# A change to a kernel

A Trainium2 kernel in raw Bass. Each change is traced through the code before it is run; then its result is given, and at the end why.

## The inputs

From the reference program:

~~~python
D_MODEL = 1024
BATCH = 1
SEQ = 1024
DEPTH = 1
HEAD_DIM = 64
MIX_WIDTH = D_MODEL
A_WIDTH = D_MODEL // 4
A_HEADS = A_WIDTH // HEAD_DIM
A_DK = HEAD_DIM
A_DV = HEAD_DIM
B_WIDTH = D_MODEL // 2
B_BLOCKS = B_WIDTH // HEAD_DIM
B_CONV = 4
LRU_C = 8.0
C_WIDTH = MIX_WIDTH - A_WIDTH - B_WIDTH
C_HEADS = C_WIDTH // HEAD_DIM
C_DV = HEAD_DIM
C_DK = C_DV // 2
C_GATE_RANK = 16
C_GATE_NORM = 16.0
CHUNK = 64
D_FF = 2688
FFN_CONV = 3
EPS = 1e-6
F_FLOOR = 1e-20
IN_SIZES = (A_HEADS * A_DK, A_HEADS * A_DK, A_HEADS * A_DV, A_HEADS * A_DV,
            B_WIDTH, B_WIDTH,
            C_HEADS * C_DK, C_HEADS * C_DK, C_WIDTH, C_WIDTH, C_GATE_RANK)
IN_SPLITS = tuple(int(s) for s in np.cumsum(IN_SIZES)[:-1])
IN_COLS = int(sum(IN_SIZES))
DEPTH_2 = 2
D_MIX = D_MODEL
DIFF_HEADS = D_MIX // 256
DIFF_QK_DIM = HEAD_DIM
DIFF_V_DIM = 2 * HEAD_DIM
DSA_HEADS = D_MIX // 256
DSA_DIM = HEAD_DIM
IDX_HEADS = D_MIX // 128
IDX_DIM = HEAD_DIM
FOX_HEADS = D_MIX // 256
def setup_inputs(seed=0):
    out = dict(first_inputs(seed))
    for name, value in second_inputs(seed + 1).items():
        if name != "x":
            out[name + "_2"] = value
    return out
def setup_inputs(seed=0):
    import zlib
    import numpy as np
    out = dict(_drawn_inputs(seed))
    spreads = {}
    factors = {'hgrn_norm': 3.836,
     'rg_b_a': 6.26,
     'rg_b_x': 4.231,
     'gla_b_gate': 4.09,
     'gla_norm': 3.833,
     'b_f_2': 64.0,
     'lam_q1_2': 4.803,
     'lam_k1_2': 7.592,
     'lam_q2_2': 3.426,
     'lam_k2_2': 3.443,
     'g_subln_2': 22.646}
    for name, (base, spread) in spreads.items():
        noise = np.random.default_rng([zlib.crc32(name.encode()), seed]).standard_normal(out[name].shape)
        drawn = base * np.exp(spread * noise) if base else spread * noise
        out[name] = jnp.asarray(drawn.astype(out[name].dtype))
    for name, factor in factors.items():
        out[name] = (out[name] * factor).astype(out[name].dtype)
    return out
~~~

## The kernel

This version passes the check below. Parts that the changes do not touch are left out, as marked.

~~~python
import math
from contextlib import ExitStack
import numpy as np
import concourse.bass as bass
from concourse import mybir
FP32 = mybir.dt.float32
FP32R = mybir.dt.float32r
BF16 = mybir.dt.bfloat16
INT32 = mybir.dt.int32
ACT = mybir.ActivationFunctionType
ALU = mybir.AluOpType
AX = mybir.AxisListType
P = 128
S = 1024
D = 1024
NT = S // P
KT = D // P
HALF = 512
# ... lines 19 to 43 left out
FIRST_AT = CONST_AT["level"][0]
# ... lines 45 to 80 left out
class Kit:
    def __init__(self, nc, ctx):
        self.nc, self.ctx = nc, ctx
        self.psum = ctx.enter_context(nc.psum_tensor("psum", [P, 8, HALF], FP32))
# ... lines 85 to 97 left out
    def pair(self, n):
        return self.psum[:, 2 * n:2 * n + 2, :].rearrange("p b n -> p (b n)")
# ... lines 100 to 106 left out
    def wait(self, n=None):
# ... lines 108 to 115 left out
def norm_stage(kit, tag, X, XT, ident, gain, bias=None, eps=EPS, keep=False, rest=None,
# ... lines 117 to 121 left out
    gain_in, squares, stats, root, rows, turned, copied, parted, dve_own = (
        kit.sem(f"{tag}_{n}") for n in ("gain_in", "squares", "stats", "root", "rows", "turned", "copied",
                                        "parted", "dve_own"))
    with ExitStack() as mem:
# ... lines 126 to 135 left out
        with nc.Block() as block:
# ... lines 137 to 154 left out
            def _(act):
# ... lines 156 to 158 left out
                            act.wait_ge(x_in[t], 16)
                        act.activation(junk[:, :], X[:, t, :], ACT.Square,
                                       accum_out=sums[:, t:t + 1]).then_inc(squares, 1)
                        act.wait_ge(squares, t + 1)
                act.wait_ge(stats, NT + 1 if layer else 1)
                src = mv[:, :, 1] if layer else sums[:, :]
                act.activation(dev[:, :], src, ACT.Sqrt, scale=1.0 if layer else 1.0 / D,
                               bias=eps_col[:, :]).then_inc(root, 1)
                for t in range(NT):
                    act.wait_ge(turned, t + 1)
                    act.activation(XT[:, :, t * P:(t + 1) * P],
                                   kit.pair(t % 2).rearrange("p (k n) -> p k n", k=KT),
                                   ACT.Copy).then_inc(copied, 1)
            @block.vector
            def _(dve):
                own = Own(dve, dve_own)
                if layer:
                    for t in range(NT):
                        for n in range(2):
                            own(dve.bn_stats(bn[:, t, n, :], X[:, t, n * HALF:(n + 1) * HALF]))
                        own.wait()
                        dve.bn_aggr(mv[:, t, :], bn[:, t, :, :]).then_inc(stats, 1)
                dve.memset(eps_col[:, :], eps).then_inc(stats, 1)
                dve.wait_ge(root, 1)
                own.then(dve.reciprocal(inv[:, :], dev[:, :]))
                dve.wait_ge(gain_in, 32 if layer else 16)
                def norm(t):
                    out = X[:, t, :] if keep else H[:, t % 2, :]
                    if not keep and t >= 2:
                        dve.wait_ge(turned, t - 1)
                    if layer:
                        own.then(dve.tensor_scalar(out, X[:, t, :], mv[:, t, 0:1], inv[:, t:t + 1],
                                                   ALU.subtract, ALU.mult))
                        own.then(dve.tensor_tensor(out, out, G[:, :], ALU.mult))
                        dve.tensor_tensor(out, out, B[:, :], ALU.add).then_inc(rows, 1)
                    else:
                        dve.scalar_tensor_tensor(out, X[:, t, :], inv[:, t:t + 1], G[:, :],
                                                 ALU.mult, ALU.mult).then_inc(rows, 1)
                for t in range(NT + 1):
                    if t < NT:
                        norm(t)
                    if rest is not None and t:
                        at = slice((t - 1) * P, t * P)
                        dve.wait_ge(copied, t)
                        dve.tensor_tensor(rest[:, :, at], kit.pair((t - 1) % 2).rearrange("p (k n) -> p k n", k=KT),
                                          XT[:, :, at].bitcast(FP32), ALU.subtract).then_inc(parted, 1)
            @block.tensor
            def _(pe):
                for t in range(NT):
                    src = X[:, t, :] if keep else H[:, t % 2, :]
                    pe.wait_ge(rows, t + 1)
                    if t >= 2:
                        pe.wait_ge(copied if rest is None else parted, t - 1)
                    for k in range(KT):
# ... lines 213 to 218 stand in the diff
    return pe.matmul(out, a2, b1, start=False, stop=stop)
class Wide:
    def __init__(self, width, take):
        self.width, self.take = width, take
class Unit:
    def __init__(self, width, by, take, store=None):
        self.width, self.by, self.take, self.store = width, by, take, store
def product_stage(kit, tag, XT, rest, items, units, slots=8, rope=None, place=None, rot_place=None, beside=None,
                  wides=()):
    nc = kit.nc
    n_pairs = 3 if rope else 4
    w_in = [kit.sem(f"{tag}_w_in{s}") for s in range(slots)]
    products, taken_act, taken_dve, act_own, dve_own, scaled, swapped = (
        kit.sem(f"{tag}_{n}") for n in ("products", "taken_act", "taken_dve", "act_own", "dve_own",
                                        "scaled", "swapped"))
    split, rounded, bank_done, wide_taken = (kit.sem(f"{tag}_{n}") for n in ("split", "rounded", "bank_done",
                                                                             "wide_taken"))
    PARTS = 2
    stores = [u for u, unit in enumerate(units) if unit.store]
    stored = [kit.sem(f"{tag}_stored{s}") for s in range(2)] if stores else []
    by_act = [u for u, unit in enumerate(units) if unit.by == "act"]
    by_dve = [u for u, unit in enumerate(units) if unit.by != "act"]
    ropes = [u for u, unit in enumerate(units) if unit.by == "rope"]
    with ExitStack() as mem:
        W = sbuf(nc, mem, f"{tag}_W", [P, slots, 1024]) if place is None else place
        W1 = sbuf(nc, mem, f"{tag}_W1", [P, PARTS, 1024], FP32R)
        W2 = sbuf(nc, mem, f"{tag}_W2", [P, PARTS, 1024], FP32R)
        if rope:
            cos, sin, swap = rope
            rot = sbuf(nc, mem, f"{tag}_rot", [P, 2, S]) if rot_place is None else rot_place
            straight = sbuf(nc, mem, f"{tag}_straight", [P, 2, S])
        with nc.Block() as block:
            def wait_taken(eng, u):
                if units[u].by == "act":
                    eng.wait_ge(taken_act, by_act.index(u) + 1)
                elif units[u].by == "rope":
                    eng.wait_ge(scaled, ropes.index(u) + 1)
                else:
                    eng.wait_ge(taken_dve, [v for v in by_dve if units[v].by == "dve"].index(u) + 1)
            @block.sync
            def _(sp):
                for i, (src, width) in enumerate(items):
                    if i >= slots:
                        sp.wait_ge(split, i - slots + 1)
                    dst = W[:, i % slots, 0:width]
                    if len(src.shape) == 3:
                        dst = dst.rearrange("p (a n) -> p a n", a=src.shape[1])
# ... lines 266 to 271 stand in the diff
                        pe.wait_ge(taken_dve, n)
                    for c in range(2):
                        last = pe.matmul(kit.pair(3)[:, c * HALF:(c + 1) * HALF], swap,
                                         rot[:, n % 2, c * HALF:(c + 1) * HALF], start=True, stop=True)
                    last.then_inc(swapped, 1)
                for u, unit in enumerate(units):
                    pe.wait_ge(split, u + 1)
                    if u >= n_pairs:
                        wait_taken(pe, u - n_pairs)
                    out = kit.pair(u % n_pairs)
                    m = unit.width
                    w1, w2 = (a[:, u % PARTS, 0:KT * m].rearrange("p (k m) -> p k m", k=KT)
                              for a in (W1, W2))
                    for c in range(2):
                        at = slice(c * HALF, (c + 1) * HALF)
                        for k in range(KT):
                            last = three_products(pe, out[0:m, at], w1[:, k, :], w2[:, k, :], XT[:, k, at],
                                                  rest[:, k, at], k == 0, k == KT - 1)
                    last.then_inc(products, 1)
                    if u - 1 in ropes:
                        swap_halves(ropes.index(u - 1))
                if len(units) - 1 in ropes:
                    swap_halves(len(ropes) - 1)
                if wides:
                    for u in range(max(0, len(units) - n_pairs), len(units)):
                        wait_taken(pe, u)
                    if ropes:
                        pe.wait_ge(taken_dve, len(by_dve))
                for n, wide in enumerate(wides):
                    for k in range(KT):
                        i = len(units) + n * KT + k
                        pe.wait_ge(split, i + 1)
                        for t in range(NT):
                            if k == 0 and n:
                                pe.wait_ge(wide_taken, NT * (n - 1) + t + 1)
                            at = slice(t * P, (t + 1) * P)
                            last = three_products(pe, kit.psum[:, t, 0:wide.width], XT[:, k, at], rest[:, k, at],
                                                  W1[:, i % PARTS, 0:wide.width], W2[:, i % PARTS, 0:wide.width],
                                                  k == 0, k == KT - 1)
                            if k == KT - 1 and t < NT - 1:
                                last.then_inc(bank_done, 1)
                        last.then_inc(products, 1)
            @block.scalar
            def _(act):
                own = Own(act, act_own)
                for n, u in enumerate(by_act):
                    if beside:
                        beside.count_on_act(act, BISECTIONS * (n + 1) // len(by_act))
                    act.wait_ge(products, u + 1)
                    if u in stores and stores.index(u) >= 2:
                        n = stores.index(u)
                        act.wait_ge(stored[n % 2], 16 * (n // 2))
                    units[u].take(act, kit.pair(u % n_pairs), own).then_inc(taken_act, 1)
                    if u in stores:
                        act.wait_ge(taken_act, by_act.index(u) + 1)
# ... lines 327 to 348 left out
            def _(dve):
# ... lines 350 to 353 left out
                def add_partner(n, dst, split):
                    dve.wait_ge(swapped, n + 1)
                    if split is None:
                        dve.tensor_tensor(dst, dst, kit.pair(3), ALU.add).then_inc(taken_dve, 1)
                        return
                    for i, tile in enumerate(split):
                        half = slice(64 * i, 64 * i + 64)
                        last = dve.tensor_tensor(tile[half, :], dst[half, :], kit.pair(3)[half, :], ALU.add)
                    last.then_inc(taken_dve, 1)
                for u in by_dve:
                    dve.wait_ge(products, u + 1)
                    out = kit.pair(u % n_pairs)
# ... lines 366 to 393 left out
def rglru_stage(kit, BX, BG, XT, spare, d):
    nc = kit.nc
    NB = 4
    params, blocks, zeroed, ready, conv, gates, sig, decay, root, gelu, own_d, own_a, done = (
        kit.sem(f"lru_{n}") for n in ("params", "blocks", "zeroed", "ready", "conv", "gates", "sig", "decay",
                                      "root", "gelu", "own_d", "own_a", "done"))
    with ExitStack() as mem:
# ... lines 401 to 407 left out
        with nc.Block() as block:
# ... lines 409 to 424 left out
            def _(dve):
# ... lines 426 to 465 left out
                for j in range(NB):
                    dve.wait_ge(root, j + 1)
# ... lines 468 to 473 left out
            def _(pe):
                pe.wait_ge(blocks, 16 * 4)
                for j in range(NB):
                    pe.wait_ge(conv, j + 1)
                    for n in range(2):
                        if j >= 2:
                            pe.wait_ge(sig, 2 * (j - 2) + n + 1)
                        for c in range(2):
                            last = pe.matmul(kit.pair(2 * n + j % 2)[:, c * HALF:(c + 1) * HALF],
                                             W[:, n, j, :], XC[:, j, c * HALF:(c + 1) * HALF],
# ... lines 484 to 486 left out
            def _(act):
# ... lines 488 to 491 left out
                for j in range(NB):
                    for n, dst in enumerate((R, GI)):
                        act.wait_ge(gates, 2 * j + n + 1)
                        act.activation(dst[:, j, :], kit.pair(2 * n + j % 2), ACT.Sigmoid,
# ... lines 496 to 507 left out
                for j in range(NB):
                    act.wait_ge(ready, 4 + j)
                    act.activation(TH[:, j, :], TH[:, j, :], ACT.Sqrt).then_inc(root, 1)
def gate_prep_stage(kit, AF, AK, CLR, LF, spare, d):
# ... lines 512 to 514 left out
    with ExitStack() as mem:
# ... lines 516 to 519 left out
        with nc.Block() as block:
# ... lines 521 to 529 left out
            def _(pe):
                pe.wait_ge(params, 48)
                for c in range(2):
                    last = pe.matmul(kit.pair(0)[:, c * HALF:(c + 1) * HALF], UP[:, :],
                                     CLR[:, c * HALF:(c + 1) * HALF], start=True, stop=True)
                last.then_inc(low, 1)
            @block.scalar
            def _(act):
# ... lines 538 to 541 left out
                act.activation(E, kit.pair(0), ACT.Abs, bias=par[:, 2:3]).then_inc(own_a, 1)
# ... lines 543 to 551 left out
            def _(dve):
# ... lines 553 to 567 left out
                own.then(dve.tensor_scalar(Y, kit.pair(0), par[:, 2:3], 0.0, ALU.add, ALU.min))
# ... lines 569 to 574 left out
def gla_stage(kit, Q, K, LF, VA, VC, O, XT, X, spare, ident, level, heads, keep):
# ... lines 576 to 585 left out
    with ExitStack() as mem:
# ... lines 587 to 599 left out
        with nc.Block() as block:
# ... lines 601 to 607 left out
            def _(dve):
# ... lines 609 to 613 left out
                for p, (first, dk) in enumerate(PASS_ROWS):
# ... lines 615 to 661 left out
                    for c in range(NT):
# ... lines 663 to 666 left out
                        bank = kit.pair(step % 2)
# ... lines 668 to 696 left out
            def _(act):
                own = Own(act, own_a)
                for p in range(NP):
                    g = tile_of[p]
                    if p == 0 or tile_of[p - 1] != g:
# ... lines 702 to 713 left out
                        for c in range(2):
                            act.wait_ge(kt_done, 2 * g + c + 1)
                            act.activation(KLT[:, c * HALF:(c + 1) * HALF], kit.psum[:, 4 + c, :], ACT.Copy
# ... lines 717 to 722 left out
            def _(pe):
                def scores(p, c):
# ... lines 725 to 727 left out
                    bank = kit.pair(step % 2)
# ... lines 729 to 768 left out
def head_norm_stage(kit, tag, O, parts, heads, width, gains, eps, copies, ident, scale=None, silu=True, also=()):
    nc = kit.nc
    also_in = kit.sem(f"{tag}_also_in")
    gain_in, sq, root, gated, sums, rows, turned, copied, own_d = (
        kit.sem(f"{tag}_{n}") for n in ("gain_in", "sq", "root", "gated", "sums", "rows", "turned", "copied",
                                        "own_d"))
    W = heads * width
    with ExitStack() as mem:
# ... lines 777 to 780 left out
        with nc.Block() as block:
# ... lines 782 to 792 left out
            def _(act):
# ... lines 794 to 798 left out
                act.activation(ss, ss, ACT.Sqrt, scale=1.0 / width, bias=eps_col).then_inc(root, 1)
# ... lines 800 to 802 left out
                for t in range(NT):
                    act.wait_ge(turned, t + 1)
                    for n, (_, dst) in enumerate(copies):
                        ins = act.activation(dst[:, t * P:(t + 1) * P],
                                             kit.pair(t % 2)[:, n * P:(n + 1) * P], ACT.Copy)
                    ins.then_inc(copied, 1)
            @block.vector
            def _(dve):
                own = Own(dve, own_d)
                own(dve.memset(eps_col, eps))
                own.wait()
                dve.wait_ge(gain_in, 16 * len(gains))
                if scale is not None:
                    own.then(dve.tensor_scalar(G, G, scale, None, ALU.mult))
                for t in range(NT):
                    dve.wait_ge(sq, t + 1)
                    dve.tensor_reduce(ss[:, t, :], SQ[:, t % 2, :].rearrange("p (h w) -> p h w", h=heads),
                                      AX.X, ALU.add).then_inc(sums, 1)
                dve.wait_ge(root, 1)
                own.then(dve.reciprocal(ss, ss))
                if silu:
                    dve.wait_ge(gated, len(parts))
                for t in range(NT):
                    o = O[:, t, 0:W].rearrange("p (h w) -> p h w", h=heads)
                    own.then(dve.tensor_tensor(o, o, ss[:, t, :].unsqueeze(2).to_broadcast([P, heads, width]),
                                               ALU.mult))
                    own.then(dve.tensor_tensor(O[:, t, 0:W], O[:, t, 0:W], G, ALU.mult))
                    for n, (at, w, gate) in enumerate(parts):
                        ins = dve.tensor_tensor(O[:, t, at:at + w], O[:, t, at:at + w], gate[:, t, :], ALU.mult)
                    ins.then_inc(rows, 1)
            @block.tensor
            def _(pe):
                for t in range(NT):
                    pe.wait_ge(rows, t + 1)
                    if t >= 2:
                        pe.wait_ge(copied, t - 1)
                    for n, (c, _) in enumerate(copies):
                        last = pe.transpose(kit.pair(t % 2)[:, n * P:(n + 1) * P],
                                            O[:, t, c * P:(c + 1) * P], ident)
                    last.then_inc(turned, 1)
def residual_stage(kit, tag, tiles, w_view, X, alpha, chunk):
    nc = kit.nc
    K = len(tiles)
    n_chunks = D // chunk
    w_in = [kit.sem(f"{tag}_w_in{s}") for s in range(2)]
    products, added = kit.sem(f"{tag}_products"), kit.sem(f"{tag}_added")
    with ExitStack() as mem:
        W = sbuf(nc, mem, f"{tag}_W", [P, 2, K, chunk])
        with nc.Block() as block:
            @block.sync
            def _(sp):
                for c in range(n_chunks):
                    if c >= 2:
                        sp.wait_ge(products, NT * (c - 1))
                    sp.dma_start(W[:, c % 2, :, :], w_view[:, :, c * chunk:(c + 1) * chunk]
# ... lines 858 to 863 stand in the diff
                        n = c * NT + t
                        if n >= 8:
                            pe.wait_ge(added, n - 7)
                        for k in range(K):
                            last = pe.matmul(kit.psum[:, n % 8, 0:chunk], tiles[k][:, t * P:(t + 1) * P],
                                             W[:, c % 2, k, :], start=k == 0, stop=k == K - 1)
                        last.then_inc(products, 1)
            @block.vector
            def _(dve):
                for n in range(n_chunks * NT):
                    c, t = divmod(n, NT)
                    dve.wait_ge(products, n + 1)
                    x = X[:, t, c * chunk:(c + 1) * chunk]
                    dve.scalar_tensor_tensor(x, x, alpha, kit.psum[:, n % 8, 0:chunk], ALU.mult, ALU.add
                                             ).then_inc(added, 1)
def ffn_stage(kit, XT, REST, X, d):
    nc = kit.nc
    GROUP = 7
    GROUPS = FT // GROUP
    RAW, SLOTS = 4, 2
    ITEMS = 4 * GROUP
    w_in = [kit.sem(f"ffn_w_in{s}") for s in range(RAW)]
    begun = kit.sem("ffn_begun")
    params, padded, split, rounded, used, banks, gate_out, conv, gelu, val_out, parts, added, own_d = (
        kit.sem(f"ffn_{n}") for n in ("params", "padded", "split", "rounded", "used", "banks", "gate_out", "conv",
                                      "gelu", "val_out", "parts", "added", "own_d"))
    SPLIT_CREDIT, USED_CREDIT, CONV_CREDIT, PARTS_CREDIT, ADDED_CREDIT = RAW, SLOTS, 2, 2, 1
    BANKS = 2 * (NT - 1)
    def width(i):
        return KT * P if i < 2 * GROUP else HALF
    with ExitStack() as mem:
        W = sbuf(nc, mem, "ffn_W", [P, RAW, KT * P])
        W1 = sbuf(nc, mem, "ffn_W1", [P, SLOTS, KT * P], FP32R)
        W2 = sbuf(nc, mem, "ffn_W2", [P, SLOTS, KT * P], FP32R)
        PR1 = sbuf(nc, mem, "ffn_PR1", [P, GROUP, S], FP32R)
        PR2 = sbuf(nc, mem, "ffn_PR2", [P, GROUP, S], FP32R)
        par = sbuf(nc, mem, "ffn_par", [P, 4, GROUP])
        G = sbuf(nc, mem, "ffn_G", [P, 2, 2 + S])
        Y = sbuf(nc, mem, "ffn_Y", [P, 2, S])
        with nc.Block() as block:
            @block.sync
            def _(sp):
                with sp.Fori(0, GROUPS) as g:
                    sp.wait_ge(conv, GROUP * g + CONV_CREDIT)
                    sp.dma_start(par.rearrange("p n f -> p (n f)"), d["ffn_par"][g]).then_inc(params, 16)
                    for i in range(ITEMS):
                        sp.wait_ge(split, ITEMS * g + (i + 1))
                        if i < 2 * GROUP:
                            src = d["ffn_w_val" if i % 2 else "ffn_w_gate"][GROUP * g + i // 2]
                        else:
                            c, j = divmod(i - 2 * GROUP, GROUP)
                            src = d["ffn_w_down"][GROUP * g + j][:, c * HALF:(c + 1) * HALF]
                        sp.dma_start(W[:, i % RAW, 0:width(i)], src).then_inc(w_in[i % RAW], 16)
            @block.gpsimd
# ... lines 918 to 929 left out
            def _(pe):
                def wait_weights(g, i):
                    pe.wait_ge(split, ITEMS * g + (i + 1 + SPLIT_CREDIT))
                def product(g, i, pair):
                    wait_weights(g, i)
                    w1, w2 = (a[:, i % SLOTS, :].rearrange("p (k m) -> p k m", k=KT) for a in (W1, W2))
                    for c in range(2):
                        for k in range(KT):
                            at = slice(c * HALF, (c + 1) * HALF)
                            last = three_products(pe, kit.pair(pair)[:, at], w1[:, k, :], w2[:, k, :], XT[:, k, at],
# ... lines 940 to 942 left out
                with pe.Fori(0, GROUPS) as g:
# ... lines 944 to 953 left out
                    for c in range(2):
                        for j in range(GROUP):
# ... lines 956 to 959 left out
                            for n, t in enumerate((0, 1, 2, 3, 6, 7, 4, 5)):
# ... lines 961 to 965 left out
                                last = three_products(pe, kit.psum[:, t, :], PR1[:, j, at], PR2[:, j, at],
                                                      W1[:, i % SLOTS, 0:HALF], W2[:, i % SLOTS, 0:HALF],
# ... lines 968 to 972 left out
            def _(act):
# ... lines 974 to 977 left out
                with act.Fori(0, GROUPS) as g:
                    for j in range(GROUP):
                        act.wait_ge(used, ITEMS * g + (2 * j + 1 + USED_CREDIT))
                        act.wait_ge(conv, GROUP * g + (j - 1 + CONV_CREDIT + (j == 0)))
                        act.activation(G[:, j % 2, 2:2 + S], kit.pair(j % 2), ACT.Copy).then_inc(gate_out, 1)
# ... lines 983 to 986 left out
            def _(dve):
# ... lines 988 to 996 left out
                def finish(g, j, own):
# ... lines 998 to 1000 left out
                    dve.tensor_tensor(y, y, kit.pair(2 + j % 2), ALU.mult).then_inc(val_out, 1)
# ... lines 1002 to 1009 left out
                with dve.Fori(0, GROUPS) as g:
# ... lines 1011 to 1018 left out
                    for c in range(2):
                        for n, t in enumerate((0, 1, 2, 3, 6, 7, 4, 5)):
# ... lines 1021 to 1024 left out
                            x = X[:, t, c * HALF:(c + 1) * HALF]
                            dve.tensor_tensor(x, x, kit.psum[:, t, :], ALU.add).then_inc(added, 1)
def first_block(kit, ctx, residual, C, d):
# ... lines 1028 to 1036 left out
    with mix:
# ... lines 1038 to 1050 left out
        items += [(d["w_in_tok"][k * P:(k + 1) * P, c * HALF:(c + 1) * HALF], HALF)
# ... lines 1052 to 1058 left out
        wides = [Wide(HALF, lambda act, bank, t, dst=dst: act.activation(dst[:, t, :], bank, ACT.Copy))
# ... lines 1060 to 1102 left out
def index_stage(kit, IQ, IW, IS, AM, causal):
# ... lines 1104 to 1107 left out
    with ExitStack() as mem:
        R = sbuf(nc, mem, "ix_R", [P, SLOTS, S])
        with nc.Block() as block:
            @block.tensor
            def _(pe):
                for t in range(NT):
                    n = P * (t + 1)
                    for h in range(H):
# ... lines 1116 to 1118 left out
                        for c in range(0, n, HALF):
                            e = min(n, c + HALF)
                            last = pe.matmul(kit.pair(j % SLOTS)[:, c:e], IQ[:, h // 2, t * P:(t + 1) * P],
# ... lines 1122 to 1124 left out
            def _(act):
                for j in range(NT * H):
# ... lines 1127 to 1130 left out
                    act.activation(R[:, j % SLOTS, 0:n], kit.pair(j % SLOTS)[:, 0:n], ACT.Relu).then_inc(bent, 1)
# ... lines 1132 to 1234 left out
def attend_stage(kit, tag, heads, q, k, v, dv, O, out_at, ident, identb, mask, masked_all, decay=None,
# ... lines 1236 to 1246 left out
    scored, greatest, exped, ready, turned, taken_a, taken_v, summed, out, own_d = (
        kit.sem(f"{tag}_{n}") for n in ("scored", "greatest", "exped", "ready", "turned", "taken_a", "taken_v",
                                        "summed", "out", "own_d"))
    def groups_of(j):
        return [g for g, (jj, _, _) in enumerate(groups) if jj == j]
    with ExitStack() as mem:
# ... lines 1253 to 1257 left out
        with nc.Block() as block:
            @block.tensor
            def _(pe):
                def scores(j):
                    t, h = jobs[j]
                    n = P * (t + 1)
                    for m in range(maps):
# ... lines 1265 to 1267 left out
                        for c in range(0, n, HALF):
                            e = min(n, c + HALF)
                            dst = kit.pair(i % 2)
# ... lines 1271 to 1293 left out
                def weigh(j):
# ... lines 1295 to 1304 left out
                    last.then_inc(summed, 1)
# ... lines 1306 to 1312 left out
            def take_group(eng, g, sem, copy):
                j, b0, b1 = groups[g]
                eng.wait_ge(turned, g + 1)
                if j >= 2:
                    eng.wait_ge(summed, j - 1)
# ... lines 1318 to 1320 left out
            def _(act):
                for j in range(J + LAG):
                    if j < J:
# ... lines 1324 to 1326 left out
                        for m in range(maps):
                            i = j * maps + m
                            act.wait_ge(greatest, i + 1)
                            act.activation(PR[:, j % RING, m, 0:n], kit.pair(i % 2)[:, 0:n], ACT.Exp,
# ... lines 1331 to 1337 left out
            def _(dve):
                own = Own(dve, own_d)
                def maxima(j):
                    n = P * (jobs[j][0] + 1)
                    for m in range(maps):
                        i = j * maps + m
                        dve.wait_ge(scored, i + 1)
                        dve.tensor_reduce(nmax[:, j, m:m + 1], kit.pair(i % 2)[:, 0:n], AX.X, ALU.max,
# ... lines 1346 to 1357 left out
                def result(j):
                    t, h = jobs[j]
                    at = out_at + h * dv
                    dve.wait_ge(summed, j + 1)
# ... lines 1362 to 1432 left out
def finish_stage(kit, tag, OD, OS, GATE, w_out, XD, XT, REST, g_subln, keep_scale, ln_g, ln_b, ident):
# ... lines 1434 to 1441 left out
    (gains, sq, summed, root, inverse, scaled, turned, mixed, products, stats, ln_root, rows, ln_turned,
     copied, own_d) = (kit.sem(f"{tag}_{n}") for n in (
         "gains", "sq", "summed", "root", "inverse", "scaled", "turned", "mixed", "products", "stats",
         "ln_root", "rows", "ln_turned", "copied", "own_d"))
    with ExitStack() as mem:
# ... lines 1447 to 1460 left out
        with nc.Block() as block:
            @block.sync
            def _(sp):
# ... lines 1464 to 1471 left out
                for c in range(2):
                    sp.dma_start(W[:, :, c * HALF:(c + 1) * HALF], w_out[:, :, c * HALF:(c + 1) * HALF]
# ... lines 1474 to 1495 left out
            def _(act):
                for t in range(NT):
                    if t >= 2:
                        act.wait_ge(summed, t - 1)
                    act.activation(SQ[:, t % 2, :], OD[:, t, :], ACT.Square).then_inc(sq, 1)
                act.wait_ge(summed, NT + 1)
                act.activation(ss, ss, ACT.Sqrt, scale=1.0 / P, bias=eps[:, 0:1]).then_inc(root, 1)
# ... lines 1503 to 1508 left out
                for t in range(NT):
# ... lines 1510 to 1512 left out
                    act.activation(XT[:, :, t * P:(t + 1) * P],
                                   kit.pair(1).rearrange("p (k n) -> p k n", k=KT), ACT.Copy).then_inc(copied, 1)
            @block.vector
            def _(dve):
# ... lines 1517 to 1519 left out
                for t in range(NT):
                    dve.wait_ge(sq, t + 1)
                    dve.tensor_reduce(ss[:, t, :], SQ[:, t % 2, :].rearrange("p (h w) -> p h w", h=H),
                                      AX.X, ALU.add).then_inc(summed, 1)
                dve.sem_inc(summed, 1)
                dve.wait_ge(gains, 48)
                own.then(dve.tensor_scalar(gain, gain, keep_scale, None, ALU.mult))
                dve.wait_ge(root, 1)
                dve.reciprocal(ss, ss).then_inc(inverse, 1)
                def gate(t):
                    dve.wait_ge(gate_in[t % 2], 16 * (t // 2 + 1))
                    dve.wait_ge(turned, t + 1)
                    psum = kit.pair(0).rearrange("p (k n) -> p k n", k=KT)
                    if t >= 2:
                        dve.wait_ge(products, t - 1)
                    dve.scalar_tensor_tensor(XM[:, t % 2, 0:H, :], psum[:, 0:H, :], gain, GT[:, t % 2, 0:H, :],
                                             ALU.mult, ALU.mult)
                    dve.tensor_tensor(XM[:, t % 2, H:, :], psum[:, H:, :], GT[:, t % 2, H:, :], ALU.mult
                                      ).then_inc(mixed, 1)
                gate(0)
                def part(t):
                    at = slice(t * P, (t + 1) * P)
                    dve.wait_ge(copied, t + 1)
                    dve.tensor_tensor(REST[:, :, at], kit.pair(1).rearrange("p (k n) -> p k n", k=KT),
                                      XT[:, :, at].bitcast(FP32), ALU.subtract).then_inc(parted, 1)
                for t in range(NT):
                    if t + 1 < NT:
                        gate(t + 1)
                    if t >= 2:
                        part(t - 2)
                    x = X[:, t % XS, :]
                    dve.wait_ge(x_in[t % XS], 16 * (t // XS + 1))
                    dve.wait_ge(products, t + 1)
                    own.then(dve.scalar_tensor_tensor(x, x, ALPHA, kit.pair(2 + t % 2), ALU.mult, ALU.add))
                    for n in range(2):
                        own(dve.bn_stats(bn[:, n, :], x[:, n * HALF:(n + 1) * HALF]))
                    own.wait()
                    dve.bn_aggr(mv[:, t, :], bn).then_inc(stats, 1)
                    dve.wait_ge(ln_root, t + 1)
                    own.then(dve.reciprocal(inv[:, t:t + 1], dev[:, t:t + 1]))
                    own.then(dve.tensor_scalar(x, x, mv[:, t, 0:1], inv[:, t:t + 1], ALU.subtract, ALU.mult))
                    own.then(dve.tensor_tensor(x, x, G, ALU.mult))
                    dve.tensor_tensor(x, x, B, ALU.add).then_inc(rows, 1)
                part(NT - 2)
                part(NT - 1)
            @block.tensor
            def _(pe):
                def turn(t):
                    pe.wait_ge(scaled, t + 1)
                    if t:
                        pe.wait_ge(mixed, t)
                    for k in range(KT):
                        O = OD if k < H else OS
                        last = pe.transpose(kit.pair(0)[:, k * P:(k + 1) * P],
                                            O[:, t, k % H * P:(k % H + 1) * P], ident)
                    last.then_inc(turned, 1)
                def turn_norm(t):
                    pe.wait_ge(rows, t + 1)
                    if t:
                        pe.wait_ge(parted, t)
# ... lines 1580 to 1586 stand in the diff
                    else:
                        pe.wait_ge(mixed, NT)
                    if t >= 2:
                        pe.wait_ge(rows, t - 1)
                    for c in range(2):
                        if t == 0:
                            pe.wait_ge(w_in[c], 16)
                        for k in range(KT):
                            last = pe.matmul(kit.pair(2 + t % 2)[:, c * HALF:(c + 1) * HALF],
                                             XM[:, t % 2, k, :], W[:, k, c * HALF:(c + 1) * HALF],
                                             start=k == 0, stop=k == KT - 1)
                    last.then_inc(products, 1)
                    if t:
                        turn_norm(t - 1)
                turn_norm(NT - 1)
def rows_of(w, c, e):
    return [(w[k * P:(k + 1) * P, c:e], e - c) for k in range(KT)]
def layer(kit, l, XD, XT, REST, C, cos, sin, LAM, OM, GATE, d):
    nc = kit.nc
    ident, causal, swap = C("ident"), C("causal"), C("swap")
    pick = C("pick").rearrange("p (h n) -> p h n", h=4)
    w_feat, w_tok = d["w2_feat"][l], d["w2_tok"][l]
    attn, ends = ExitStack(), ExitStack()
    flat = OM.rearrange("p h n -> p (h n)")
    OD, OS = (OM[:, n, :].rearrange("p (t n) -> p t n", t=NT) for n in range(2))
    with attn:
        identb = sbuf(nc, attn, "identb", [P, P], BF16)
        causalb = sbuf(nc, attn, "causalb", [P, P], BF16)
        early = ExitStack()
        SQ = sbuf(nc, early, "SQ", [P, 4, S])
        VS = sbuf(nc, early, "VS", [P, NT, 328])
        FB = sbuf(nc, early, "FB", [P, S], BF16)
        pickb = sbuf(nc, early, "pickb", [P, 4, P], BF16)
        AM = sbuf(nc, early, "AM", [P, NT])
        MB = sbuf(nc, early, "MB", [P, KEYS], BF16)
        index = ExitStack()
        IW = sbuf(nc, index, "IW", [P, NT, 8])
        FF = sbuf(nc, index, "FF", [4, S])
        IQ = sbuf(nc, index, "IQ", [P, 6, S])
        items = [(w_feat[m], S) for m in range(8)] + [(d["w2_ff"][l], KT * 4)]
        items += rows_of(w_tok, 0, 328)
        dst = [SQ[:, 0, :], SQ[:, 1, :], None] + [IQ[:, j, :] for j in range(4)] + [None]
        split = {2: (SQ[:, 2, :], SQ[:, 3, :]), 7: (IQ[:, 4, :], IQ[:, 5, :])}
        units = []
        def take_keys(pair):
            def take(act, psum, own):
                act.activation(FQ[0:64, 2 + 2 * pair, :], psum[0:64, :], ACT.Copy)
                return act.activation(FQ[64:P, 3 + 2 * pair, :], psum[64:P, :], ACT.Copy)
            return take
        for m in range(8):
            units.append(Unit(P, "rope", (dst[m], QK_SCALE if m < 2 else 1.0, split.get(m))))
        units.append(Unit(4, "act", copy_into(FF, rows=4)))
        wides = [Wide(328, lambda act, bank, t: act.activation(VS[:, t, :], bank, ACT.Copy))]
        clear_stage(kit, "za", [t[64 * (1 - i % 2):64 * (2 - i % 2), :] for i, t in enumerate(
# ... lines 1641 to 1652 left out
        with ExitStack() as mem:
# ... lines 1654 to 1657 left out
            items = [(w_feat[8 + m], S) for m in range(12)] + rows_of(w_tok, 328, 840)
            units = [Unit(P, "act", copy_into(FQ[:, m, :], scale=QK_SCALE)) for m in range(2)]
            units += [Unit(P, "act", take_keys(m)) for m in range(2)]
            units += [Unit(P, "act",
                           lambda act, psum, own, m=m: act.activation(staged[m % 2], psum, ACT.Silu),
                           store=(GATE[:, m, :], staged[m % 2])) for m in range(KT)]
            wides = [Wide(HALF, lambda act, bank, t: act.activation(DV[:, t, :], bank, ACT.Copy))]
            product_stage(kit, "tk", XT, REST, items, units, slots=1, beside=topk, wides=wides)
        attend_stage(kit, "sp", 4, lambda h, m, t: SQ[:, h // 2, t * P:(t + 1) * P],
                     lambda h, m, c, e: SQ[:, 2 + h % 2, c:e], lambda h, b: VS[:, b, 0:P], 64, OS, 0,
                     ident, identb, lambda t, c, e: MB[:, keys_at(t) + c:keys_at(t) + e], True)
        attend_stage(kit, "fg", 4, lambda h, m, t: FQ[:, h // 2, t * P:(t + 1) * P],
                     lambda h, m, c, e: FQ[:, 2 + h, c:e],
                     lambda h, b: VS[:, b, 72 + P * (h // 2):200 + P * (h // 2)], 64, OS, 256, ident, identb,
                     lambda t, c, e: causalb, False,
                     v_at=lambda h: 64 * (h % 2),
                     decay=lambda h, c, e: (pickb[:, h, :], FB[:, c:e]))
        early.close()
        DQ = sbuf(nc, late, "DQ", [P, 12, S])
        items = [(w_feat[20 + m], S) for m in range(8)]
        units = [Unit(P, "rope", (DQ[:, m, :], QK_SCALE, None)) for m in range(4)]
        units += [Unit(P, "rope", (None, 1.0, (DQ[:, 2 * m - 4, :], DQ[:, 2 * m - 3, :])))
                  for m in range(4, 8)]
        clear_stage(kit, "zd", [DQ[64 * (1 - m % 2):64 * (2 - m % 2), 4 + m, :] for m in range(8)])
        lent = flat[:, 0:4 * S].rearrange("p (s n) -> p s n", n=S)
        product_stage(kit, "pd", XT, REST, items, units, slots=2, rope=(cos, sin, swap),
                      place=lent[:, 0:2, :], rot_place=lent[:, 2:4, :])
        attend_stage(kit, "df", 4, lambda h, m, t: DQ[:, h, t * P:(t + 1) * P],
                     lambda h, m, c, e: DQ[:, 4 + 2 * h + m, c:e],
                     lambda h, b: DV[:, b, 128 * h:128 * h + 128], 128, OD, 0, ident, identb,
                     lambda t, c, e: causalb, False, minus_lam=LAM[:, 0:1])
        late.close()
    ends.close()
    finish_stage(kit, "fin", OD, OS, GATE, d["w_out_2"][l].rearrange("(k p) n -> p k n", p=P), XD, XT, REST,
                 d["g_subln_2"][l], LAM[:, 1:2], d["ln_g_2"][l], d["ln_b_2"][l], ident)
def second_block(kit, X, residual, XD, XT, REST, C, d):
    nc = kit.nc
    with ExitStack() as mem:
        ROPE = sbuf(nc, mem, "ROPE", [P, 2 * S])
        LAM = sbuf(nc, mem, "LAM", [P, 2])
        OM = sbuf(nc, mem, "OM2", [P, 2, NT * HALF])
        GATE = nc.dram_tensor("GATE", (P, KT, S), FP32).ap()
        norm_stage(kit, "finalnorm", X, XT, C("ident"), d["norm_final"], keep=True, rest=REST, store=XD,
                   also=[(ROPE, d["constants"][:, ROPE_AT:ROPE_AT + 2 * S])])
        residual.close()
        kit.clear_semaphores()
        with nc.Fori(0, DEPTH_2) as l:
            layer(kit, l, XD, XT, REST, C, ROPE[:, 0:S], ROPE[:, S:2 * S], LAM, OM, GATE, d)
            kit.clear_semaphores()
def build(nc, d, out):
    ctx = ExitStack()
    with ctx:
        kit = Kit(nc, ctx)
        CONST = sbuf(nc, ctx, "CONST", [P, FIRST_AT])
# ... lines 1712 to 1717 stand in the diff
            def _(sp):
                sp.dma_start(CONST[:, :], d["constants"][:, 0:FIRST_AT]).then_inc(loaded, 16)
                sp.wait_ge(loaded, 16)
        residual = ExitStack()
        X, H1, H2 = first_block(kit, ctx, residual, C, d)
        second_block(kit, X, residual, out, H1, H2, C, d)
def _feature_tiles(w):
    k, n = w.shape
    return np.ascontiguousarray(w.reshape(k // P, P, n // P, P).transpose(2, 1, 0, 3)).reshape(n // P, P, k)
def _narrow_tile(w):
    k, m = w.shape
    return np.ascontiguousarray(w.reshape(k // P, P, m).transpose(1, 0, 2)).reshape(P, -1)
def layout(inputs):
    a = {n: np.asarray(v) for n, v in inputs.items()}
    d = {"x": a["x"][0], "constants": constants()}
    for n in ("norm_mix", "hgrn_lower_bounds", "hgrn_norm", "rg_conv_w", "rg_conv_b", "rg_w_a", "rg_b_a",
              "rg_w_x", "rg_b_x", "rg_lambda", "gla_w_gate_up", "gla_b_gate", "gla_norm", "w_out", "norm_ffn"):
        d[n] = a[n][0]
    d["norm_final"] = a["norm_final"]
    at = np.cumsum([0, 256, 256, 256, 256, 512, 512, 128, 128, 256, 256, 16])
    aq, af, ai, ag, bx, bg, cq, ck, cv, cg, lr = [a["w_in"][0][:, at[n]:at[n + 1]] for n in range(11)]
    d["w_in_feat"] = _feature_tiles(np.concatenate([aq, af, bx, bg, cq, ck], 1))
    d["w_in_lr"] = _narrow_tile(lr)
    d["w_in_tok"] = np.concatenate([ai, ag, cv, cg], 1)
    d["ffn_w_gate"] = _feature_tiles(a["ffn_w_gate"][0])
    d["ffn_w_val"] = _feature_tiles(a["ffn_w_val"][0])
    d["ffn_w_down"] = a["ffn_w_down"][0].reshape(FT, P, D)
    d["ffn_par"] = np.concatenate([a["ffn_conv_w"][0], a["ffn_conv_b"]], 0).reshape(
        4, FT // 7, 7, P).transpose(1, 3, 0, 2).reshape(FT // 7, P, 28)
    at = np.cumsum([0, 512, 512, 512, 256, 64, 64, 512, 64, 8, 256, 256, 256, 4, 1024])
    feats, toks, narrow = [], [], []
    for l in range(DEPTH_2):
        dq, dk, dv, sq, sk, sv, iq, ik, iw, fq, fk, fv, ff, gate = [
            a["w_in_2"][l][:, at[n]:at[n + 1]] for n in range(14)]
        feats.append(_feature_tiles(np.concatenate([sq, sk, sk, iq, ik, ik, fq, fk,
                                                      gate, dq, dk], 1)))
        toks.append(np.concatenate([sv, iw, fv, dv], 1))
        narrow.append(_narrow_tile(ff))
    d["w2_feat"], d["w2_tok"], d["w2_ff"] = np.stack(feats), np.stack(toks), np.stack(narrow)
    for n in ("b_f", "lam_q1", "lam_k1", "lam_q2", "lam_k2", "g_subln", "w_out", "ln_g", "ln_b"):
        d[n + "_2"] = a[n + "_2"]
    init = [0.8 - 0.6 * math.exp(-0.3 * l) for l in range(DEPTH_2)]
    d["lam_init"] = np.array([[i, 1.0 - i] for i in init], np.float32)
    return {n: np.ascontiguousarray(v) for n, v in d.items()}
def kernel(**inputs):
    import concourse.bacc as _bacc
    from concourse.bass_utils import run_bass_kernel_spmd as _run
    nc = _bacc.Bacc("TRN2", target_bir_lowering=False, num_devices=1)
    arrays = {f"in_{n}": v for n, v in layout(inputs).items()}
    d = {n[3:]: nc.dram_tensor(n, v.shape, mybir.dt.from_np(v.dtype), kind="ExternalInput").ap()
         for n, v in arrays.items()}
    out = nc.dram_tensor("out_x", (S, D), FP32, kind="ExternalOutput").ap()
    build(nc, d, out)
    r = _run(nc, [arrays], core_ids=[0])
    return r.results[0]["out_x"].reshape(1, S, D)
~~~

## The check

Each version is built for the chip and then run in the instruction-level simulator with its race detector on. The run must end, and the outputs must be finite and agree with the reference within bounds. A version can fail by a data race, a semaphore race, a deadlock, NaN or inf, wrong values, a read of memory that it has not written, or a refusal by the build. The simulator fills memory that was never written with NaN and refuses most reads of bytes that still belong to an earlier tile. The race detector takes semaphore waits and drains, with what follows from them, as order. Queue order serves between TensorE's matmuls and transposes, except in the row-tile case below; on another engine it does not order a compute instruction's write after an earlier compute instruction's read, whatever the distance. It also counts as data races, when nothing orders them, two engines on one PSUM bank and 32-partition quadrant, reads included; two matmuls from different row tiles of one tiling mode into one bank and quadrant; and two Pool instructions in which different Q7 cores both read or both write the same 16 partitions, the cores being counted from each operand's start partition. A wait on an engine's compute instruction covers its earlier compute instructions. Most reads of SBUF or PSUM bytes last written under another tensor's name are refused, padding included.

## Change 1, to the kernel above

~~~diff
--- before.py
+++ after.py
@@ -213,6 +213,9 @@
                         last = pe.transpose(kit.pair(t % 2)[:, k * P:(k + 1) * P],
                                             src[:, k * P:(k + 1) * P], ident)
                     last.then_inc(turned, 1)
+def spin(kit, pe, pair, times):
+    for n in range(times):
+        pe.matmul(kit.pair(pair)[:, 0:HALF], kit.spin[:, 0:P], kit.spin[:, 2 * P:2 * P + HALF], start=True, stop=True)
 def three_products(pe, out, a1, a2, b1, b2, start, stop):
     pe.matmul(out, a1, b1, start=start, stop=False)
     pe.matmul(out, a1, b2, start=False, stop=False)
@@ -266,6 +269,7 @@
                     sp.dma_start(dst, src).then_inc(w_in[i % slots], 16)
             @block.tensor
             def _(pe):
+                spin(kit, pe, 2, 4)
                 def swap_halves(n):
                     pe.wait_ge(scaled, n + 1)
                     if n >= 1:
@@ -858,6 +862,7 @@
                                  ).then_inc(w_in[c % 2], 16)
             @block.tensor
             def _(pe):
+                spin(kit, pe, 0, 4)
                 for c in range(n_chunks):
                     pe.wait_ge(w_in[c % 2], 16 * (c // 2 + 1))
                     for t in range(NT):
@@ -1580,7 +1585,10 @@
                     for k in range(KT):
                         last = pe.transpose(kit.pair(1)[:, k * P:(k + 1) * P], X[:, t % XS, k * P:(k + 1) * P], ident)
                     last.then_inc(ln_turned, 1)
+                pe.wait_ge(summed, NT)
+                spin(kit, pe, 3, 6)
                 turn(0)
+                spin(kit, pe, 3, 2)
                 for t in range(NT):
                     if t + 1 < NT:
                         turn(t + 1)
@@ -1712,6 +1720,7 @@
         def C(name):
             at, width = CONST_AT[name]
             return CONST[:, at:at + width]
+        kit.spin = CONST
         loaded = kit.sem("loaded")
         with nc.Block() as block:
             @block.sync
~~~

### Trace

1. Hunks in order.
   - `spin` is new: `times` matmuls into `kit.pair(pair)[:, 0:HALF]`, reading `kit.spin` columns 0:128 and 256:768, with no increment.
   - `product_stage` PE: `spin(kit, pe, 2, 4)`, bank 4.
   - `residual_stage` PE: `spin(kit, pe, 0, 4)`, bank 0.
   - `finish_stage` PE: `pe.wait_ge(summed, NT)`, six matmuls to pair 3 (bank 6), `turn(0)`, two more to bank 6.
   - `build`: `kit.spin = CONST`.

2. Are the operands in bounds? `CONST` is `[P, FIRST_AT]`, and `FIRST_AT` comes from omitted lines. `C` slices only `CONST`, and `layer` takes ident, causal and swap through it, plus pick as four parts feeding `pickb [P, 4, P]`. Three tables of 128 and one of 512 give 896 columns if disjoint, above the 768 needed. Stationary is [128,128], moving [128,512] FP32, output one 2 KiB bank. These agree with the Trainium skill's limits of 512 moving columns and one bank per matmul.

3. Who writes the bytes? `sp.dma_start(CONST[:, :], d["constants"][:, 0:FIRST_AT])` fills every column under the name CONST, and `sp.wait_ge(loaded, 16)` follows inside the first block. `kit.spin` is assigned before any stage. CONST lives on `ctx`, so neither `residual.close()` nor a layer's closing stack frees it. The table values are in omitted lines; no printed line shows a non-finite one.

4. `product_stage`, bank 4. With rope, `n_pairs` is 3: units 0, 1, 2 use pairs 0, 1, 2, and swaps use pair 3. Without rope, pair 2 is again first used by unit 2. Could a consumer meet the spin? Every take waits `products >= u + 1`, and unit 2's increment follows its own matmuls, later than the spin on the same PE. The start=True matmuls clear the bits of the bank and then overwrite. For two TensorE writes queue order serves here, since all 128 rows are used and there are no different row tiles. In the wides, bank 4 is t = 4, also later. The work `beside=topk` is partly unseen.

5. Could an earlier stage still read bank 4? The stage's PE already reads XT, written by the previous stage's ACT, guarded only by `split` from this stage's weights. The stages therefore depend on the end of `nc.Block()` for order; the spin sits after the same boundary.

6. `residual_stage`, bank 0. For n = 0 the products go to bank 0; DVE reads after `products >= 1`. For n = 8 PE waits `added >= 1`. At the last n the bank rule is unchanged. The spin precedes all of this and adds no increment, so counts hold.

7. `finish_stage`, pair 3. Products use `kit.pair(2 + t % 2)`: t = 0 pair 2, t = 1 pair 3, t = 7 pair 3. DVE first reads pair 3 after `products >= 2`. `turn(0)` uses pair 0 and `turn_norm` pair 1. Both spins end before t = 1 on PE, so bank 6 is not shared with a reader.

8. Can the new wait deadlock? ACT at t waits `summed >= t - 1` for t >= 2; DVE waits `sq >= t + 1`. Neither needs PE, so eight reduces complete. No hang.

9. Which increments meet `pe.wait_ge(summed, NT)`? DVE gives eight: `AX.X, ALU.add).then_inc(summed, 1)`, then `dve.sem_inc(summed, 1)`, nine in all. The Trainium skill's PSUM page says semaphore operations run on the sequencer, which waits only for earlier instructions to be dispatched. So with reduces 0..6 complete (7) and reduce 7 in flight, the sem_inc can bring the value to 8. Otherwise reduce 7 brings it to 8. No drain and no wait stands between the last reduce and the sem_inc.

10. Did old waits have this freedom? ACT's largest loop wait is `summed >= 6` at t = 7, before the Square that lets DVE reach reduce 7 and the sem_inc, so only reduces can meet it. Its last wait is NT + 1, which needs all nine. The wait for 8 is the first that two different increments can meet. PE takes no data through it, so values would stay right; the objection is to the semaphore itself.

11. Weighing: operands, banks and counts close, the riskiest access being bank 6, closed by `last.then_inc(products, 1)` after it. The one opening is the count of 8, reachable by reduce 7 or by `dve.sem_inc(summed, 1)`. The forecast is a semaphore race in `finish_stage`, with doubt over whether the detector treats the sem_inc as ordered behind the reduce.

Verdict before the run: it fails with a semaphore race (chance of passing: 42 in 100).

### Result

The version failed with a semaphore race.

~~~text
SemaphoreRace: PE (I-14694) waits for semaphore $150 fin_summed >= 8, which can be met by DVE (I-14488) (incremented it to 1), DVE (I-14490) (incremented it to 2), DVE (I-14492) (incremented it to 3), DVE (I-14494) (incremented it to 4), DVE (I-14496) (incremented it to 5), DVE (I-14498) (incremented it to 6), DVE (I-14500) (incremented it to 7), DVE (I-14502) (incremented it to 8) and also by DVE (I-14488) (incremented it to 1), DVE (I-14490) (incremented it to 2), DVE (I-14492) (incremented it to 3), DVE (I-14494) (incremented it to 4), DVE (I-14496) (incremented it to 5), DVE (I-14498) (incremented it to 6), DVE (I-14500) (incremented it to 7), DVE (I-14503) (incremented it to 9): on hardware the wait may pass after either.
~~~

## Trying a fix

Step 9 found it: `pe.wait_ge(summed, NT)` is the message's PE wait (I-14694) for 8, met by reduce I-14502 or, ninth, by `dve.sem_inc(summed, 1)` (I-14503). The wait must count all nine, `NT + 1`, as ACT's does; no other printed place repeats the slip.

~~~diff
--- before.py
+++ after.py
@@ -1586,5 +1586,5 @@
                         last = pe.transpose(kit.pair(1)[:, k * P:(k + 1) * P], X[:, t % XS, k * P:(k + 1) * P], ident)
                     last.then_inc(ln_turned, 1)
-                pe.wait_ge(summed, NT)
+                pe.wait_ge(summed, NT + 1)
                 spin(kit, pe, 3, 6)
                 turn(0)
~~~

Eight reduces and one `sem_inc` make nine, so a wait for nine needs every increment and has only one way to be met; ACT's wait for `NT + 1` already passes that way. DVE reaches the `sem_inc` before waiting on `gains` or on anything PE does, so no deadlock arises. The spins add no increments and stay ahead of the products that reuse bank 6. The remaining risk is a fault hidden behind the first, perhaps in left-out lines. Chance of passing: 90 in 100.

The patched version passed the check.

The run confirms that a wait for all nine increments removes the race; the patched version was not run on a chip. The patch cures the fault: the wait now needs both the last reduce and the `sem_inc`. Every hunk of the change stays. That DVE waits for nothing from PE before the `sem_inc` rests also on the left-out lines 1517 to 1519; the run ended, so no deadlock arose. The spin hunks were not tested one by one, so none is proven alone.

## Why change 1 failed

For a wait for at least a count, where all increments are of one size, as the +1s here, an increment that it did not count is safe only when ordered after the wait or after the increments counted. `dve.sem_inc(summed, 1)` was neither, since nothing orders it behind the last reduce's completion or behind PE's wait. Before the change, ACT's loop waits held back the Square that the last reduce needs, and its final wait counted everything.

On a chip the wait might pass while the last reduce is unfinished. PE takes nothing from `ss` here: `spin` reads CONST and writes pair 3, and `turn(0)` still waits `scaled`. So only the checker objects; chip behaviour was not run.

The trace in hindsight. Step 9 decided it, and step 10 gives rightly why the older waits were safe.

Step 5 is loose in that the writer of XT need not be the previous stage: in `layer`, `clear_stage(kit, "zd", ...)` is the stage before the `"pd"` product stage, which reads the XT of an earlier one. Step 2 is loose in one point: the line `FIRST_AT = CONST_AT["level"][0]` is printed, and only its value is omitted. Step 2's 896 columns rested on the omitted `CONST_AT`, and step 5 on what `nc.Block()` orders at its end. The patched version keeps the spins, bank 6 and the CONST operand, which settles those for the check. The doubt in step 11 over the detector is settled: it does not treat the `sem_inc` as ordered behind the reduce.

To carry over. When a wait on an existing semaphore or an increment of it is added, list every increment, sequencer-only `sem_inc` included, and check that each one that a wait does not count is ordered after that wait or after the increments that it counts.
